# A change to a kernel

A Trainium2 kernel in raw Bass. Each change is traced through the code before it is run; then its result is given, and at the end why.

## The inputs

From the reference program:

~~~python
D_MODEL = 1024
BATCH = 1
SEQ = 1024
DEPTH = 1
DEC_BATCH = 8
DEC_SEQ = 1
PAST_LEN = 4096
PAGE_SIZE = 128
N_META = 16
SB_HEADS = 8
SB_HEAD_DIM = 64
SB_WIDTH = SB_HEADS * SB_HEAD_DIM
SB_BLOCK = 128
SB_SCALE = SB_HEAD_DIM ** -0.5
SB_BIAS_INIT = -6.0
HG_HEADS = 4
HG_DK = 128
HG_DV = 128
HG_KW = HG_HEADS * HG_DK
HG_VW = HG_HEADS * HG_DV
HG_CHUNK = 64
HG_SCALE = HG_DK ** -0.5
MIX_WIDTH = SB_WIDTH + HG_VW
IN_WIDTH = 3 * SB_WIDTH + 2 * HG_KW + 2 * HG_VW
SPLITS = (SB_WIDTH, 2 * SB_WIDTH, 3 * SB_WIDTH, 3 * SB_WIDTH + HG_KW,
          3 * SB_WIDTH + 2 * HG_KW, 3 * SB_WIDTH + 2 * HG_KW + HG_VW)
PEER_HEADS = 8
PEER_N_KEYS = 128
PEER_N_EXPERTS = PEER_N_KEYS * PEER_N_KEYS
PEER_QDIM = 256
PEER_HALF = PEER_QDIM // 2
PEER_TOPK = 16
PEER_BLOCK = 128
DN_ALPHA = (2.0 * DEPTH) ** 0.25
DN_BETA = (8.0 * DEPTH) ** -0.25
EPS = 1e-5
kernel_name = 'hymba_sb_hgrn2_peer_step'
F32 = jnp.float32
~~~

The reference program's inputs, by name, type and shape:

~~~text
x_prompt: float32 [1, 1024, 1024]
x_sample: float32 [8, 1, 1024]
cache_k: float32 [1, 320, 128, 8, 64]
cache_v: float32 [1, 320, 128, 8, 64]
state_hgrn: float32 [1, 8, 4, 128, 128]
page_table: int32 [8, 32]
meta_tokens: float32 [16, 1024]
emb_ln_g: float32 [1024]
emb_ln_b: float32 [1024]
w_in: float32 [1, 1024, 3584]
sb_bias: float32 [1, 8]
lb_param: float32 [2, 512]
sb_norm_g: float32 [1, 512]
hg_norm_g: float32 [1, 512]
w_out: float32 [1, 1024, 1024]
ln1_g: float32 [1, 1024]
ln1_b: float32 [1, 1024]
w_pq: float32 [1, 1024, 2048]
peer_sub_keys: float32 [1, 8, 2, 128, 128]
peer_u: float32 [1, 16384, 1024]
peer_v: float32 [1, 16384, 1024]
ln2_g: float32 [1, 1024]
ln2_b: float32 [1, 1024]
~~~

## The kernel

This version passes the check below. Parts that the changes do not touch are left out, as marked.

~~~python
import concourse.bass as bass
from concourse import mybir
from contextlib import ExitStack, contextmanager
F32 = mybir.dt.float32
I32 = mybir.dt.int32
U32 = mybir.dt.uint32
ALU = mybir.AluOpType
ACT = mybir.ActivationFunctionType
AX = mybir.AxisListType
P = 128
D = 1024
SEQ, N_META, N_SAMPLE = 1024, 16, 8
# ... lines 13 to 29 left out
PEER_HEADS, N_KEYS, TOPK, HALF = 8, 128, 16, 128
# ... lines 31 to 93 left out
TURN = 5
# ... lines 95 to 102 left out
def project_and_decode(nc, io, scr):
# ... lines 104 to 117 left out
    for i, c0 in enumerate(COL_ORDER):
        if c0 < Q_SB + SB_WIDTH:
            units += [("turned", i, c, r) for r in range(3) for c in range(2)]
        elif i in f_groups:
            heads = [(a, r) for a in range(2) for r in range(3)]
            units += [("f", i, *heads[0]), ("f", i, *heads[1])]
            for j in range(2, PAIR_ITEMS):
                units += [("f", i, *heads[j]), ("q", i + 1, *heads[j - 2])]
            units += [("q", i + 1, *heads[-2]), ("q", i + 1, *heads[-1])]
        elif i not in q_groups:
            units += [("rows", i, b, 0) for b in range(NB)]
    needs = [{"sample": 0, "turned": min(3 * u[3] + 3, NB - 1)}.get(u[0], NB - 1) for u in units]
# ... lines 130 to 205 left out
        later, after = sb("later", [P, GROUPS, SB_HEADS]), sb("after", [P, GROUPS, SB_HEADS])
# ... lines 207 to 842 left out
    proj, o_hg, H, C, R2 = scr["proj"], scr["o_hg"], HG_HEADS, CHUNK, PAIR_ROWS
# ... lines 844 to 961 left out
                    pe.wait_ge(S_ready, c)
                for h in range(H):
                    d = slice(h * HG_D, (h + 1) * HG_D)
                    ins = nc.tensor.matmul(ps_o[j][0:R2, d], qs[j][:, h, 0:R2], S[j][:, h, :], start=False, stop=True, skip_group_check=True)
                pe.drain().then_inc(o_ready, 1)
            pe.wait_ge(consts, 1)
            within(0)
            for c in range(N_PAIR):
                if c + 1 < N_PAIR:
                    within(c + 1)
                outputs(c)
        @block.scalar
        def _(act):
            for name, c0, r0, n in outs:
                act.dma_start(io[name], proj[r0:r0 + n, c0:c0 + SB_WIDTH]).then_inc(rows_out, 16)
            for c in range(N_PAIR + 1):
                if c < N_PAIR:
                    j = c % 2
                    act.wait_ge(k_turned, c + 1)
                    if c >= 2:
                        act.wait_ge(kv_ready, c - 1)
                    nc.scalar.copy(kn[j][:, :], ps_k[j][0:R2, :]).then_inc(kn_ready, 1)
                if c > 0:
                    w = c - 1
                    act.wait_ge(o_ready, w + 1)
                    if w >= 4:
                        act.wait_ge(o_stored[w % 4], 32 * (w // 4))
                    nc.scalar.copy(o[w % 4][:, :], ps_o[w % 2][0:R2, :]).then_inc(o_read, 1)
        @block.vector
        def _(dve):
            def mask(c):
                dve.wait_ge(a_ready, c + 1)
                if c >= 2:
                    dve.wait_ge(o_ready, c - 1)
                of_a = ps_a[c % 2][:, 0:2 * SECOND * H].rearrange("p (h t) -> p h t", h=H)
                nc.vector.tensor_tensor(both(score[c % 2][0:C, :, :]), both(of_a[0:C, :, :]), causal[0:C, :, :, :], ALU.mult).then_inc(score_ready, 1)
                nc.vector.tensor_tensor(score[c % 2][SECOND:R2, :, SECOND:R2], of_a[SECOND:R2, :, SECOND:R2],
                                        causal[SECOND:R2, :, 1, :], ALU.mult).then_inc(score_ready, 1)
            dve.wait_ge(consts, 1)
            dve.wait_ge(decay_loaded, 16)
            pairs = decay[:, :, :].rearrange("p (c a) h -> p c a h", a=2)
            nc.vector.tensor_tensor(decay2[:, :, :], pairs[:, :, 0, :], pairs[:, :, 1, :], ALU.mult)
            dve.drain()
            mask(0)
            for c in range(N_PAIR):
                if c + 1 < N_PAIR:
                    mask(c + 1)
                dve.wait_ge(kv_ready, c + 1)
                if c > 0:
                    dve.wait_ge(o_ready, c)
                for h in range(H):
                    nc.vector.scalar_tensor_tensor(out=S[(c + 1) % 2][:, h, :], in0=S[c % 2][:, h, :], scalar=decay2[:, c, h:h + 1],
                                                   in1=ps_kv[c % 2][:, h * HG_D:(h + 1) * HG_D], op0=ALU.mult, op1=ALU.add)
                dve.drain().then_inc(S_ready, 1)
R_TILES = 13
FB = SEQ // P
SAMPLE_BLOCK = FB
MIX_GROUPS = ((0,), (1, 2), (3, 4, 5), (6, 7, SAMPLE_BLOCK))
STEPS = FB * PEER_HEADS
SAMPLE_AFTER = 7 * PEER_HEADS
SAMPLE_ROUTE_STEP = 50
QUAD, QS = 32, 4
# ... lines 1024 to 1030 stand in the diff
        for n, t in enumerate(slots):
            attend.setdefault(first + n // each, []).append((g, t))
        for i, b in enumerate(MIX_GROUPS[g]):
            scale[scale_from + i] = b
        for hd in range(PEER_HEADS):
            score.setdefault(score_from + hd // per_step, []).append((g, hd))
    mix = {k + 1: b for k, b in scale.items()}
    turn = {k + 2: b for k, b in scale.items()}
    return scale, mix, turn, score, attend
ATT_LEAD, ATT_TRAIL = 3, 3
def attention_blocks(g):
    return [b for b in MIX_GROUPS[g] if b != SAMPLE_BLOCK]
def attention_tiles(g):
    top = attention_blocks(g)[-1]
    return [(pair, kb, s) for pair in range(SB_HEADS // 2) for kb in range(top, -2, -1) for s in range(2)]
def stream(nc, io, scr):
    o_sb, o_hg, proj, xn_scr, h_scr, score, tail = (scr[n] for n in ("o_sb", "o_hg", "proj", "xn", "h", "score", "tail"))
    u_rows, v_rows = io["peer_u"][0], io["peer_v"][0]
    K, H, NS, R = TOPK, PEER_HEADS, N_SAMPLE, R_TILES
    SCALE, MIX, TURN, SCORE, ATTEND = front_steps()
    TILES = [attention_tiles(g) for g in range(len(MIX_GROUPS))]
    TILE0 = [sum(len(t) for t in TILES[:g]) for g in range(len(MIX_GROUPS))]
    att_cols = lambda g: P * len(attention_blocks(g))
    PAIRS = SB_HEADS // 2
    LOAD_PAIR = {}
    for k, slots in ATTEND.items():
        for g, t in slots:
            per_pair = len(TILES[g]) // PAIRS
            if t >= 0 and t % per_pair == 0 and t // per_pair + 2 < PAIRS:
                LOAD_PAIR.setdefault(max(x for x in ATTEND if (g, t + per_pair - 2) in ATTEND[x]), []).append((g, t // per_pair + 2))
    for g in range(2, len(MIX_GROUPS)):
        LOAD_PAIR[min(x for x in ATTEND if ATTEND[x][0][0] == g) - 1] = [(g, 0), (g, 1)]
    SEEN_AT = 3 * SB_DIM
    GROUP_OF = {b: (g, i) for g, blocks in enumerate(MIX_GROUPS) for i, b in enumerate(blocks)}
    tokens = lambda b: NS if b == SAMPLE_BLOCK else P
    group_tokens = lambda g: sum(tokens(b) for b in MIX_GROUPS[g])
    stores_upto = lambda g: sum(len(MIX_GROUPS[x]) for x in range(g + 1))
    route_no = lambda k: k if k <= SAMPLE_ROUTE_STEP + 2 else k + 1
    SAMPLE_ROUTE_NO = SAMPLE_ROUTE_STEP + 3
    row_u = lambda k, s: (32 * k - K if k > 0 else 0) + (2 * H if k > SAMPLE_AFTER else 0) + s
    row_v = lambda k, s: (32 * k + 2 * K if k + 1 < STEPS else 32 * k + K) + (2 * H if k >= SAMPLE_AFTER else 0) + s
    row_su = lambda s: 32 * SAMPLE_AFTER + K + s
    row_sv = lambda s: 32 * SAMPLE_AFTER + K + H + s
    read_at = {H * b + H + 1: b for b in range(FB - 1) if H * (b + 1) != SAMPLE_AFTER}
    read_at[SAMPLE_AFTER + 1] = SAMPLE_BLOCK
    FREE = [k not in ATTEND and k not in MIX for k in range(STEPS)]
    H_COPY = [k for k in range(STEPS) if FREE[k] and (k % H == 0 or not FREE[k - 1])]
    copies_upto = lambda k: sum(c <= k for c in H_COPY)
    mixes_before = lambda k: 1 + sum(x < k for x in MIX)
    tiles_before = lambda k: TILE0[1] + sum(0 <= t < len(TILES[g]) for x in ATTEND if x < k for g, t in ATTEND[x])
    last_free = lambda k: max((x for x in range(k) if FREE[x]), default=-1)
    with ExitStack() as ctx:
        sb = lambda n, s, d=F32: ctx.enter_context(nc.sbuf_tensor("st_" + n, s, d))
        pb = lambda n, s: ctx.enter_context(nc.psum_tensor("st_" + n, s, F32))
        sem = ctx.enter_context(stage_semaphores(nc, "st_"))
        rows = [sb(f"rows{n}", [P, D]) for n in range(R)]
        w_out = sb("w_out", [P, DC, D])
        keysT = sb("keysT", [P, 2 * H, N_KEYS + 1])
        gain1, shift1, gain2, shift2 = (sb(n, [P, D]) for n in ("gain1", "shift1", "gain2", "shift2"))
        mix_gain = sb("mix_gain", [P, DC])
        ident = sb("ident", [P, P])
        KR = N_PROMPT
# ... lines 1093 to 1184 left out
        def _(sp):
            count = {"stores": 0}
            def load_inputs(b):
# ... lines 1188 to 1192 left out
                for pair in range(PAIRS):
                    sp.wait_ge(o_stored[pair], 16 * (GROUP_OF[b][0] + 1))
# ... lines 1195 to 1229 left out
            def load_scores(k):
# ... lines 1231 to 1233 left out
                sp.wait_ge(score_stored[hd], 16 * stores_upto(GROUP_OF[b][0]))
# ... lines 1235 to 1284 left out
            for k in range(STEPS):
                if k + 2 < STEPS:
# ... lines 1287 to 1289 left out
                for g, pair in LOAD_PAIR.get(k, ()):
                    load_pair(g, pair)
                for g, hd in SCORE.get(k + 1, ()):
                    load_w_pq(g, hd)
                if k % H == H - 1 and k + 1 < STEPS:
# ... lines 1295 to 1314 left out
        def _(pool):
# ... lines 1316 to 1363 left out
            for k in range(STEPS):
# ... lines 1365 to 1375 left out
            gather_values(STEPS - 1)
        @block.scalar
        def _(act):
# ... lines 1379 to 1398 left out
            def copy_hT(b):
                i, n = GROUP_OF[b][1], tokens(b)
# ... lines 1401 to 1407 left out
            def copy_scores(g, hd):
                q, N = g * H + hd, group_tokens(g)
                for p in range(2):
                    act.wait_ge(q_ready[p], q + 1)
                    if q > 0:
                        act.wait_ge(qT_used, q)
                    nc.scalar.copy(qT[:, p, 0:N], ps_q[p][:, 0:N])
                    nc.scalar.activation(sq[:, p, 0:N], ps_q[p][:, 0:N], ACT.Square)
                    act.drain().then_inc(qT_ready[p], 1)
                for i, b in enumerate(MIX_GROUPS[g]):
                    st, n = len(stores), tokens(b)
                    act.wait_ge(s_ready, st + 1)
                    if st >= 3:
                        old_g, old_hd = stores[st - 3]
                        act.wait_ge(score_stored[old_hd], 16 * stores_upto(old_g) if (g, hd) != (old_g, old_hd) else 0)
                    nc.scalar.copy(sc_out[st % 3][0:n, :], ps_s[0:n, 0:SCW])
                    nc.scalar.copy(q_stat[0:n, i, :, hd, :],
                                   ps_s[0:n, N_KEYS:N_KEYS + 2 * 130].rearrange("p (a b) -> p a b", a=2)[:, :, 0:2])
                    act.drain().then_inc(s_used, 1)
                    act.dma_start(score[b * H + hd, 0:n, :], sc_out[st % 3][0:n, :]).then_inc(score_stored[hd], 16)
                    stores.append((g, hd))
                act.sem_inc(stat_ready, 1)
# ... lines 1430 to 1452 left out
                    act.wait_ge(z_ready, T + 1)
                    nc.scalar.activation(soft_t[T % 4][0:nk, lo:W], z_t[T % 4][0:nk, lo:W], ACT.Abs)
                    act.drain()
                    nc.scalar.activation(soft_t[T % 4][0:nk, lo:W], soft_t[T % 4][0:nk, lo:W], ACT.Exp, scale=-1.0)
                    act.drain()
                    nc.scalar.activation(soft_t[T % 4][0:nk, lo:W], soft_t[T % 4][0:nk, lo:W], ACT.Ln, bias=1.0).then_inc(log_ready, 1)
                if 0 <= t + 3 < NT:
                    T, nk, lo, W, head = tile_of(g, t + 3)
                    act.wait_ge(logits_ready, T + 1)
                    if T >= 4:
                        act.wait_ge(x_ready, T - 3)
                    nc.scalar.activation(z_t[T % 4][0:nk, lo:W], ps_q[T % 2][0:nk, lo:W], ACT.Identity, bias=sb_bias[0:nk, head:head + 1]).then_inc(z_ready, 1)
                if 0 <= t < NT:
                    T, nk, lo, W, head = tile_of(g, t)
                    act.wait_ge(x_ready, T + 1)
                    nc.scalar.activation(wt_t[T % 3][0:nk, lo:W], wt_t[T % 3][0:nk, lo:W], ACT.Exp).then_inc(wt_ready, 1)
            def exps(k):
                r, j = route_no(k), k % 3
                act.wait_ge(best_ready, r + 1)
                nc.scalar.activation(soft[j][:, :], best[r % 2][:, :], ACT.Exp, bias=neg_best[r % 2][:, :], accum_out=e_sum[j][:, :])
                act.drain().then_inc(exp_ready, 1)
            def copy_h(k):
                b = k // H
                act.wait_ge(h_loaded[b % 2], 16 * (b // 2 + 1))
                act.wait_ge(dots_ready, k)
                act.wait_ge(mix_read, mixes_before(k))
                act.wait_ge(x_ready, tiles_before(k))
                for n in range(2):
                    nc.scalar.copy(ps_m[:, n * 512:(n + 1) * 512], h[b % 2][:, n * 512:(n + 1) * 512])
                act.drain().then_inc(h_copied, 1)
            def weights(k):
                act.wait_ge(dots_ready, k + 1)
                nc.scalar.activation(act_in[k % 2][:, :], act_in[k % 2][:, :], ACT.Gelu).then_inc(gelu_ready, 1)
            act.wait_ge(ident_ready, 1)
            act.wait_ge(bias_loaded, 16)
            act.preload_act_table_set("natural_log_exp_and_others")
            for t in range(-ATT_LEAD, len(TILES[0]) + ATT_TRAIL):
                attend(0, t)
            for n in range(4):
                act.wait_ge(t_ready, n + 1)
                src = ps_t[:, :].rearrange("p (n k) -> p n k", n=4)
                nc.scalar.copy(keysT[:, 4 * n:4 * n + 4:2, 0:N_KEYS], src[:, 0:4:2, :])
                nc.scalar.copy(keysT[:, 4 * n + 1:4 * n + 4:2, 1:N_KEYS + 1], src[:, 1:4:2, :])
                act.drain().then_inc(t_used, 1)
            turns["n"] = 4
            act.sem_inc(keys_ready, 1)
            act.wait_ge(consts, 1)
            measure(0)
            copy_mT(0)
            copy_hT(0)
            for hd in range(H):
                copy_scores(0, hd)
            exps(0)
            exps(1)
            for k in range(STEPS):
                if k in SCALE:
                    measure(SCALE[k])
                if k in TURN:
                    copy_hT(TURN[k])
                if k in MIX:
                    copy_mT(MIX[k])
                if k in ATTEND:
# ... lines 1515 to 1521 stand in the diff
                    copy_h(k + 1)
                if k + 2 < STEPS:
# ... lines 1524 to 1529 stand in the diff
                    nc.scalar.activation(s_soft[0:H * NS, :], best[r % 2][0:H * NS, :], ACT.Exp, bias=neg_best[r % 2][0:H * NS, :],
                                         accum_out=s_sum[0:H * NS, :])
                    act.drain().then_inc(exp_ready, 1)
                if k == SAMPLE_AFTER:
                    act.wait_ge(t_dots, 1)
                    nc.scalar.activation(t_act[:, :], t_act[:, :], ACT.Gelu).then_inc(t_gelu, 1)
        @block.tensor
        def _(pe):
            turns = {"n": 0}
            scored = {"n": 0}
            outputs = {"n": 0}
            mixed = {"n": 0}
            spreads = {"n": 0}
            def turn_four(src, c0):
                n = turns["n"]
                if n > 0:
                    pe.wait_ge(t_used, n)
                if outputs["n"] > 0:
                    pe.wait_ge(o_read, outputs["n"])
                for c in range(4):
                    ins = nc.tensor.transpose(ps_t[:, c * P:(c + 1) * P], src[:, (c0 + c) * P:(c0 + c + 1) * P], ident[:, :])
                turns["n"] = n + 1
                return ins
            def mix(b):
                pe.wait_ge(m_ready, b + 1)
                turn_four(m, 0).then_inc(t_ready, 1)
                turn_four(m, 4).then_inc(t_ready, 1)
                pe.drain().then_inc(m_turned, 1)
                pe.wait_ge(mT_ready, b + 1)
                pe.wait_ge(w_out_ready, 1)
                if b > 0:
                    pe.wait_ge(mix_read, b)
                    free = last_free(next(x for x in MIX if MIX[x] == b))
                    if free >= 0:
                        pe.wait_ge(dots_ready, free + 1)
                for n in range(2):
                    for c in range(DC):
                        ins = nc.tensor.matmul(ps_m[:, n * 512:(n + 1) * 512], mT[:, c, :], w_out[:, c, n * 512:(n + 1) * 512],
                                               start=(c == 0), stop=(c == DC - 1))
                ins.then_inc(mix_ready, 1)
                mixed["n"] += 1
            def warm(count):
                for _ in range(count):
                    nc.tensor.matmul(ps_q[0][:, :], ident[:, :], w_out[:, 0, 0:512], start=True, stop=True, skip_group_check=True)
            def attend(g, t):
                NT, per_pair = len(TILES[g]), len(TILES[g]) // PAIRS
                W, b0, top = att_cols(g), attention_blocks(g)[0], attention_blocks(g)[-1]
                if t == -ATT_LEAD:
                    if turns["n"] > 0:
                        pe.wait_ge(t_used, turns["n"])
                    if mixed["n"] > 0:
                        pe.wait_ge(mix_read, mixed["n"])
                    free = last_free(min((x for x in ATTEND if ATTEND[x][0] == (g, t)), default=0))
                    if free >= 0:
                        pe.wait_ge(dots_ready, free + 1)
                def place(n):
                    pair, kb, s = TILES[g][n]
                    return TILE0[g] + n, PAIRS * g + pair, kb, s, N_META if kb < 0 else P, max(kb - b0, 0) * P
                if 0 <= t - 2 < NT:
                    T, pc, kb, s, nk, lo = place(t - 2)
                    d0 = s * SB_DIM
                    pe.wait_ge(wt_ready, T + 1)
# ... lines 1592 to 1638 left out
            def score_head(g, hd):
                q, N = g * H + hd, group_tokens(g)
                pe.wait_ge(hT_ready, stores_upto(g))
                pe.wait_ge(w_loaded[q % 2], 16 * (q // 2 + 1))
                for p in range(2):
                    if q > 0:
                        pe.wait_ge(qT_ready[p], q)
                    for c in range(DC):
                        ins = nc.tensor.matmul(ps_q[p][:, 0:N], w_pq[q % 2][:, p, c, :], hT[:, c, 0:N],
                                               start=(c == 0), stop=(c == DC - 1))
                    ins.then_inc(q_ready[p], 1)
                pe.drain().then_inc(w_used, 1)
                for p in range(2):
                    pe.wait_ge(qT_ready[p], q + 1)
                for i, b in enumerate(MIX_GROUPS[g]):
                    n, t0, W = tokens(b), i * P, N_KEYS + 1
                    if scored["n"] > 0:
                        pe.wait_ge(s_used, scored["n"])
                    if spreads["n"] > 0:
                        pe.wait_ge(spread_read, spreads["n"])
                    for p in range(2):
                        nc.tensor.matmul(ps_s[0:n, p * W:(p + 1) * W], qT[:, p, t0:t0 + n], keysT[:, 2 * hd + p, :], start=True, stop=True)
                        ins = nc.tensor.matmul(ps_s[0:n, 2 * W + p:2 * W + p + 1], sq[:, p, t0:t0 + n], one[:, :], start=True, stop=True)
                    ins.then_inc(s_ready, 1)
                    scored["n"] += 1
                pe.drain().then_inc(qT_used, 1)
            def spread_both(k):
                n = spreads["n"]
                first, last = (0 if k + 1 < STEPS else K), (2 * K if k >= 0 else K)
                pe.wait_ge(s_used, scored["n"])
                pe.wait_ge(e_ready, min(k + 2, STEPS))
                if k >= 0:
                    pe.wait_ge(weight_ready, k + 1)
                    pe.wait_ge(spread_read, n)
                for j in range(QS):
                    ins = nc.tensor.matmul(ps_s[:, 2 * K * j + first:2 * K * j + last], pick_tokens[:, j, :], both[k % 2][:, first:last], start=True, stop=True)
                ins.then_inc(spread_ready, 1)
                spreads["n"] = n + 1
            def values(k):
                b, hd = k // H, k % H
                if hd == 0 and k > 0:
                    pe.wait_ge(y_read, k // H + (k >= SAMPLE_AFTER))
                pe.wait_ge(diag_ready, k + 1)
                for q in range(QS):
                    for c in range(2):
                        for j in range(QS):
                            n = row_v(k, QS * q + j)
                            if c == 0:
                                pe.wait_ge(row_loaded[n % R], 16 * (n // R + 1))
                            ins = nc.tensor.matmul(ps_y[j * QUAD:(j + 1) * QUAD, c * 512:(c + 1) * 512], diag[k % 2][:, QS * j + q, :],
                                                   rows[n % R][:, c * 512:(c + 1) * 512],
                                                   start=(hd == 0 and q == 0), stop=(hd == H - 1 and q == QS - 1), skip_group_check=True)
                            if c == 1:
                                ins.then_inc(row_used[n % R], 1)
                pe.drain().then_inc(v_done, 1)
            def sample_values():
                pe.wait_ge(y_read, SAMPLE_AFTER // H)
                pe.wait_ge(t_diag_ready, 1)
                for s in range(H):
                    n = row_sv(s)
                    pe.wait_ge(row_loaded[n % R], 16 * (n // R + 1))
                    for c in range(2):
                        ins = nc.tensor.matmul(ps_y[0:NS, c * 512:(c + 1) * 512], t_diag[:, s, :], rows[n % R][:, c * 512:(c + 1) * 512],
                                               start=(s == 0), stop=(s == H - 1), skip_group_check=True)
                    ins.then_inc(row_used[n % R], 1)
                pe.drain().then_inc(t_done, 1)
            pe.wait_ge(ident_ready, 1)
            pe.wait_ge(masks_ready, 1)
            for t in range(-ATT_LEAD, len(TILES[0]) + ATT_TRAIL):
                attend(0, t)
            pe.wait_ge(keys_centred, 1)
            for n in range(4):
                turn_four(keys[n // 2], 4 * (n % 2)).then_inc(t_ready, 1)
            pe.wait_ge(keys_ready, 1)
            pe.wait_ge(consts, 1)
            pe.wait_ge(w_out_ready, 1)
            warm(6)
            mix(0)
            warm(6)
            turn(0)
            for hd in range(H):
                score_head(0, hd)
                if hd == 4:
                    spread_both(-1)
            for k in range(STEPS):
                if k in TURN:
                    turn(TURN[k])
                if k in MIX:
# ... lines 1727 to 1736 stand in the diff
            values(STEPS - 1)
        @block.vector
        def _(dve):
            def scale(b):
                dve.wait_ge(sq_ready, b + 1)
                nc.vector.tensor_tensor(sums[:, :], sums[:, :], inv_n[:, :], ALU.mult)
                dve.drain()
                nc.vector.tensor_scalar(sums[:, :], sums[:, :], EPS, None, ALU.add)
                dve.drain()
                inverse_root(nc, dve, rms[:, :], sums[:, :], n_t[:, 0:5], n_bits[:, 0:5])
                if b > 0:
                    dve.wait_ge(m_turned, b)
                nc.vector.tensor_scalar(m[:, 0:512], in_sb[:, :], rms[:, 0:1], None, ALU.mult)
                for n in range(HG_HEADS):
                    c, d = slice(n * HG_D, (n + 1) * HG_D), slice(512 + n * HG_D, 512 + (n + 1) * HG_D)
                    nc.vector.scalar_tensor_tensor(out=m[:, d], in0=in_hg[:, c], scalar=rms[:, n + 1:n + 2], in1=gate[:, c],
                                                   op0=ALU.mult, op1=ALU.mult)
                dve.drain().then_inc(m_ready, 1)
                dve.sem_inc(in_used, 1)
            def layer_norm(x, n, gain, shift):
                layer_norm_stats(nc, dve, stats[0:n, :], mv[0:n, :], x)
                nc.vector.tensor_scalar(var[0:n, 0:1], mv[0:n, 1:2], EPS, None, ALU.add)
                dve.drain()
                inverse_root(nc, dve, rstd[0:n, 0:1], var[0:n, 0:1], n_t[0:n, 0:1], n_bits[0:n, 0:1])
                nc.vector.scalar_tensor_tensor(out=x, in0=x, scalar=mv[0:n, 0:1], in1=gain, op0=ALU.subtract, op1=ALU.mult)
                dve.drain()
                return nc.vector.scalar_tensor_tensor(out=x, in0=x, scalar=rstd[0:n, 0:1], in1=shift, op0=ALU.mult, op1=ALU.add)
            def first_norm(b):
                dve.wait_ge(xn_loaded, 16 * (b + 1))
                dve.wait_ge(mix_ready, b + 1)
                if b > 0:
                    dve.wait_ge(h_turned, b)
                    dve.wait_ge(h_stored, 16 * b)
                nc.vector.scalar_tensor_tensor(out=hst[:, :], in0=xn[:, :], scalar=DN_ALPHA, in1=ps_m[:, :], op0=ALU.mult, op1=ALU.add)
                dve.drain()
                dve.sem_inc(mix_read, 1)
                dve.sem_inc(xn_used, 1)
                layer_norm(hst[:, :], P, gain1[:, :], shift1[:, :])
                dve.drain().then_inc(h_ready, 1)
            def query_norms(g, heads):
                nb, h0, h1 = len(MIX_GROUPS[g]), heads[0], heads[-1] + 1
                cut = lambda t: t[:, 0:nb, h0:h1, :]
                dve.wait_ge(stat_ready, g * H + h1)
                s1, s2 = q_stat[:, 0:nb, 0, h0:h1, :], q_stat[:, 0:nb, 1, h0:h1, :]
                nc.vector.tensor_scalar(cut(q_mean), s1, 1.0 / HALF, None, ALU.mult)
                dve.drain()
                nc.vector.tensor_tensor(cut(q_mean), cut(q_mean), cut(q_mean), ALU.mult)
                dve.drain()
                nc.vector.scalar_tensor_tensor(out=cut(q_var), in0=s2, scalar=1.0 / HALF, in1=cut(q_mean), op0=ALU.mult, op1=ALU.subtract)
                dve.drain()
                nc.vector.tensor_scalar(cut(q_var), cut(q_var), 0.0, EPS, ALU.max, ALU.add)
                dve.drain()
                inverse_root(nc, dve, cut(q_rstd[g % 2]), cut(q_var), cut(q_t), cut(q_bits))
            def top16(vals, idx, x, tmp):
                nc.vector.max(vals[:, 0:8], x)
                dve.drain()
                nc.vector.max_index(idx[:, 0:8], vals[:, 0:8], x)
                nc.vector.match_replace(tmp, vals[:, 0:8], x, LOWEST)
                dve.drain()
                nc.vector.max(vals[:, 8:16], tmp)
                dve.drain()
                nc.vector.max_index(idx[:, 8:16], vals[:, 8:16], tmp)
# ... lines 1799 to 1834 left out
            def route(k):
                b, hd, r = k // H, k % H, route_no(k)
                g, i = GROUP_OF[b]
                choose(r, P, q_rstd[g % 2][:, i, hd, :])
                if k >= 4:
                    dve.wait_ge(v_done, k - 3)
                nc.vector.scalar_tensor_tensor(out=both[(k + 1) % 2][:, 0:K], in0=expert_f[:, 0, :], scalar=float(N_KEYS), in1=expert_f[:, 1, :],
                                               op0=ALU.mult, op1=ALU.add)
                dve.drain()
                nc.vector.tensor_copy(expert[k % 4][:, :], both[(k + 1) % 2][:, 0:K])
                dve.drain().then_inc(e_ready, 1)
            def value_inputs(k):
                x0, x1 = (0 if k + 1 < STEPS else QS), (2 * QS if k >= 0 else QS)
                part = ps_s[:, 0:2 * K * QS].rearrange("p (j x r) -> p j x r", j=QS, r=QS)[:, :, x0:x1, :]
                dve.wait_ge(spread_ready, k + 2)
                nc.vector.tensor_tensor(spread[:, :, x0:x1, :], part,
                                        own_slot[:, :].unsqueeze(1).unsqueeze(1).broadcast_to([P, QS, x1 - x0, QS]), ALU.mult)
                dve.drain().then_inc(spread_read, 1)
                nc.vector.tensor_reduce(own_both[:, :, x0:x1], spread[:, :, x0:x1, :], AX.X, ALU.add)
                dve.drain()
                if k >= 0:
                    if k >= 2:
                        dve.wait_ge(v_done, k - 1)
                    nc.vector.tensor_tensor(diag[k % 2][:, :, :].rearrange("p (j x) t -> p j x t", j=QS),
                                            own_token[:, :].unsqueeze(1).unsqueeze(1).broadcast_to([P, QS, QS, QUAD]),
                                            own_both[:, :, QS:2 * QS].unsqueeze(3).broadcast_to([P, QS, QS, QUAD]), ALU.mult)
                    dve.drain().then_inc(diag_ready, 1)
                if k + 1 < STEPS:
                    nc.vector.tensor_copy(expert_v[(k + 1) % 4][:, :].rearrange("p (j x) -> p j x", j=QS), own_both[:, :, 0:QS])
                    dve.drain().then_inc(ev_ready, 1)
            def route_sample():
                r, n = SAMPLE_ROUTE_NO, H * NS
                dve.wait_ge(sc_loaded[r % 2], 16 * (r // 2 + 8))
                s1 = sc[r % 2][0:n, N_KEYS:N_KEYS + 2]
                s2 = sc[r % 2][0:n, 2 * N_KEYS + 2:2 * N_KEYS + 4]
                v = var[0:n, 0:2]
                nc.vector.tensor_scalar(rstd[0:n, 0:2], s1, 1.0 / HALF, None, ALU.mult)
                dve.drain()
                nc.vector.tensor_tensor(rstd[0:n, 0:2], rstd[0:n, 0:2], rstd[0:n, 0:2], ALU.mult)
                dve.drain()
                nc.vector.scalar_tensor_tensor(out=v, in0=s2, scalar=1.0 / HALF, in1=rstd[0:n, 0:2], op0=ALU.mult, op1=ALU.subtract)
                dve.drain()
                nc.vector.tensor_scalar(v, v, 0.0, EPS, ALU.max, ALU.add)
                dve.drain()
                inverse_root(nc, dve, rstd[0:n, 2:4], v, n_t[0:n, 0:2], n_bits[0:n, 0:2])
                top_keys(r, n, 0)
                choose(r, n, rstd[0:n, 2:4])
                nc.vector.scalar_tensor_tensor(out=s_expert[0:n, :], in0=expert_f[0:n, 0, :], scalar=float(N_KEYS), in1=expert_f[0:n, 1, :],
                                               op0=ALU.mult, op1=ALU.add)
                dve.drain()
            def sample_gates():
                n = H * NS
                dve.wait_ge(exp_ready, SAMPLE_ROUTE_NO + 1)
                nc.vector.reciprocal(s_sum[0:n, :], s_sum[0:n, :])
                dve.drain()
                nc.vector.tensor_scalar(s_soft[0:n, :], s_soft[0:n, :], s_sum[0:n, :], None, ALU.mult)
                dve.drain().then_inc(tail_ready, 1)
            def dot(n, hb, out):
                dve.wait_ge(row_loaded[n % R], 16 * (n // R + 1))
                nc.vector.tensor_tensor_reduce(out=rows[n % R][:, :], in0=rows[n % R][:, :], in1=hb, scale=1.0, scalar=0.0,
                                               op0=ALU.mult, op1=ALU.add, accum_out=out).then_inc(row_used[n % R], 1)
            def dots(k):
                b = k // H
                if k % H == 0:
                    dve.wait_ge(h_loaded[b % 2], 16 * (b // 2 + 1))
                if FREE[k]:
                    dve.wait_ge(h_copied, copies_upto(k))
# ... lines 1902 to 1908 stand in the diff
                            read_sums(k // H - 1 + (k > SAMPLE_AFTER), read_at[k])
                    for g, t in slots[s * len(slots) // (K - 2):(s + 1) * len(slots) // (K - 2)]:
                        attend(g, t)
                dve.drain().then_inc(dots_ready, 1)
            def attend(g, t):
                NT, b0, W = len(TILES[g]), attention_blocks(g)[0], att_cols(g)
                def place(n):
                    pair, kb, s = TILES[g][n]
                    return TILE0[g] + n, s, N_META if kb < 0 else P, max(kb - b0, 0) * P
                if 0 <= t + 1 < NT:
                    T, s, nk, lo = place(t + 1)
                    dve.wait_ge(log_ready, T + 1)
                    out = soft_t[T % 4]
                    nc.vector.scalar_tensor_tensor(out=out[0:nk, lo:W], in0=z_t[T % 4][0:nk, lo:W], scalar=0.0, in1=out[0:nk, lo:W],
                                                   op0=ALU.max, op1=ALU.add).then_inc(soft_ready, 1)
                if 0 <= t < NT:
                    T, s, nk, lo = place(t)
                    dve.wait_ge(run_ready, T + 1)
                    if T >= 3:
                        dve.wait_ge(wt_used, T - 2)
                    out = wt_t[T % 3]
                    nc.vector.tensor_tensor(out[0:nk, lo:W], z_t[T % 4][0:nk, lo:W], ps_m[0:nk, s * 512 + lo:s * 512 + W],
                                            ALU.subtract).then_inc(x_ready, 1)
            def weights(k):
                dve.wait_ge(exp_ready, route_no(k) + 1)
                nc.vector.reciprocal(e_inv[:, :], e_sum[k % 3][:, :])
                dve.wait_ge(gelu_ready, k + 1)
                dve.drain()
                nc.vector.scalar_tensor_tensor(out=both[k % 2][:, K:2 * K], in0=act_in[k % 2][:, :], scalar=e_inv[:, :], in1=soft[k % 3][:, :],
                                               op0=ALU.mult, op1=ALU.mult)
                dve.drain().then_inc(weight_ready, 1)
            def read_sums(n, b):
                if n > 0:
                    dve.wait_ge(y_stored, 16 * n)
                if b == SAMPLE_BLOCK:
                    dve.wait_ge(t_done, 1)
                    nc.vector.scalar_tensor_tensor(out=y[0:NS, :], in0=h_rep[0:NS, :], scalar=DN_ALPHA, in1=ps_y[0:NS, :], op0=ALU.mult, op1=ALU.add)
                    dve.drain().then_inc(y_read, 1)
                else:
                    dve.wait_ge(v_done, H * (b + 1))
                    nc.vector.scalar_tensor_tensor(out=y[:, :], in0=h[b % 2][:, :], scalar=DN_ALPHA, in1=ps_y[:, :], op0=ALU.mult, op1=ALU.add)
                    dve.drain().then_inc(y_read, 1)
                    dve.sem_inc(h_used, 1)
            def second_norm(b):
                n = tokens(b)
                layer_norm(y[0:n, :], n, gain2[0:n, :], shift2[0:n, :])
                dve.drain().then_inc(y_ready, 1)
            for t in range(-ATT_LEAD, len(TILES[0]) + ATT_TRAIL):
                attend(0, t)
            dve.wait_ge(keys_loaded, 32)
            for j in range(2):
                kv = keys[j][:, :].rearrange("k (n c) -> k n c", n=H)
                mean = key_mean[:, H * j:H * j + H]
                nc.vector.tensor_reduce(mean, kv, AX.X, ALU.add)
                dve.drain()
                nc.vector.tensor_scalar(mean, mean, 1.0 / HALF, None, ALU.mult)
                dve.drain()
                nc.vector.tensor_tensor(kv, kv, mean.unsqueeze(2).broadcast_to([P, H, HALF]), ALU.subtract)
            dve.drain().then_inc(keys_centred, 1)
            dve.wait_ge(consts, 1)
            nc.vector.tensor_copy(iota16[:, :], iota_i[:, :])
            dve.wait_ge(w_out_loaded, 32)
            for c in range(DC):
                nc.vector.tensor_scalar(w_out[:, c, :], w_out[:, c, :], mix_gain[:, c:c + 1], None, ALU.mult)
            dve.drain().then_inc(w_out_ready, 1)
            scale(0)
            dve.wait_ge(norms_loaded, 64)
            first_norm(0)
            query_norms(0, (0, 1))
            best_keys(0, 0)
            route(0)
            value_inputs(-1)
            best_keys(1, 0)
            route(1)
            for k in range(STEPS):
                dots(k)
                if k + 2 < STEPS:
# ... lines 1986 to 1993 stand in the diff
                if k == SAMPLE_ROUTE_STEP:
                    route_sample()
                if k == SAMPLE_ROUTE_STEP + 1:
                    sample_gates()
                if k == SAMPLE_ROUTE_STEP + 5:
                    dve.wait_ge(tail_loaded, 16 * 3 * K)
                    nc.vector.tensor_copy(te[:, :], te_f[:, :])
                    dve.drain().then_inc(te_ready, 1)
                if k in read_at:
                    second_norm(read_at[k])
                if k in SCALE:
                    scale(SCALE[k])
                if k in MIX:
                    first_norm(MIX[k])
                if k == SAMPLE_AFTER:
                    read_sums(SAMPLE_AFTER // H - 1, SAMPLE_AFTER // H - 1)
                    for s in range(H):
                        dot(row_su(s), h_rep[:, :], t_act[:, s:s + 1])
                    dve.drain().then_inc(t_dots, 1)
                    dve.wait_ge(t_gelu, 1)
                    nc.vector.tensor_tensor(t_weight[:, :], t_act[:, :], tg[:, :], ALU.mult)
                    dve.drain()
                    nc.vector.tensor_tensor(t_diag[:, :, :], own[:, :].unsqueeze(1).broadcast_to([P, H, NS]),
                                            t_weight[:, :].unsqueeze(2).broadcast_to([P, H, NS]), ALU.mult)
                    dve.drain().then_inc(t_diag_ready, 1)
                    second_norm(SAMPLE_AFTER // H - 1)
            value_inputs(STEPS - 1)
            read_sums(FB, FB - 1)
            second_norm(FB - 1)
PHASES = 9
def hybrid_step(nc, io, scr):
    stages = (project_and_decode, hgrn_steps, stream)
    for stage in stages[:PHASES]:
        stage(nc, io, scr)
_OUTS = [("y_prompt", (1, SEQ, D)), ("y_sample", (N_SAMPLE, 1, D)),
         ("k_prompt", (1, 1, N_PROMPT, SB_HEADS, SB_DIM)), ("v_prompt", (1, 1, N_PROMPT, SB_HEADS, SB_DIM)),
         ("s_prompt", (1, 1, HG_HEADS, HG_D, HG_D)),
         ("k_sample", (1, N_SAMPLE, 1, SB_HEADS, SB_DIM)), ("v_sample", (1, N_SAMPLE, 1, SB_HEADS, SB_DIM)),
         ("s_sample", (1, N_SAMPLE, HG_HEADS, HG_D, HG_D))]
_VIEWS = {"k_prompt": (N_PROMPT, SB_WIDTH), "v_prompt": (N_PROMPT, SB_WIDTH), "k_sample": (N_SAMPLE, SB_WIDTH),
          "v_sample": (N_SAMPLE, SB_WIDTH), "y_prompt": (SEQ, D), "y_sample": (N_SAMPLE, D),
          "s_prompt": (HG_HEADS, HG_D, HG_D), "s_sample": (N_SAMPLE, HG_HEADS, HG_D, HG_D)}
_SCRATCH = [("xn", (MIX_ROWS, D)), ("proj", (MIX_ROWS, IN_WIDTH)), ("o_sb", (MIX_ROWS, SB_WIDTH)),
            ("o_hg", (MIX_ROWS, HG_WIDTH)), ("h", (NB * P, D)), ("score", (NB * PEER_HEADS, P, SCW)),
            ("factors", (HG_HEADS, P, N_CHUNK * 4 * CHUNK)), ("decay", (P, N_CHUNK * HG_HEADS)), ("qT", (SB_HEADS // 2, P, ROWS)), ("kT", (SB_HEADS // 2, P, ROWS)), ("o_heads", (N_SAMPLE * SB_HEADS, SB_WIDTH)), ("tail", (2, PEER_HEADS * N_SAMPLE, TOPK))]
_KIND = "Internal"
def kernel(**inputs):
    import numpy as _np
    import concourse.bacc as _bacc
    from concourse import mybir as _mybir
    from concourse.bass_utils import run_bass_kernel_spmd as _run
    nc = _bacc.Bacc("TRN2", target_bir_lowering=False, num_devices=1)
    arrays, io, scr = {}, {}, {}
    for name, a in inputs.items():
        a = _np.ascontiguousarray(a)
        arrays[f"in_{name}"] = a
        io[name] = nc.dram_tensor(f"in_{name}", a.shape, _mybir.dt.from_np(a.dtype), kind="ExternalInput").ap()
    w_pq = _np.reshape(inputs["w_pq"][0], (DC, P, PEER_HEADS, 2, HALF)).transpose(2, 1, 3, 0, 4)
    mix_gain = _np.concatenate([inputs["sb_norm_g"][0], inputs["hg_norm_g"][0]])
    laid_out = {"w_pq_heads": _np.reshape(w_pq, (PEER_HEADS, P, 2 * DC * HALF)),
                "mix_gain": _np.reshape(mix_gain, (DC, P)).transpose(1, 0)}
    for name, a in laid_out.items():
# ... lines 2056 to 2064 left out
    return tuple(_np.reshape(r.results[0][f"out_{name}"], shape) for name, shape in _OUTS)
~~~

## The check

Each version is built for the chip and then run in the instruction-level simulator with its race detector on. The run must end, and the outputs must be finite and agree with the reference within bounds. A version can fail by a data race, a semaphore race, a deadlock, NaN or inf, wrong values, a read of memory that it has not written, or a refusal by the build. The simulator fills memory that was never written with NaN and refuses most reads of bytes that still belong to an earlier tile.

## Change 1, to the kernel above

~~~diff
--- before.py
+++ after.py
@@ -1024,7 +1024,7 @@
 SCW = 2 * N_KEYS + 4
 def front_steps():
     scale, score, attend = {}, {}, {}
-    plan = {1: (0, 3, 3, 6, 4), 2: (8, 7, 15, 20, 1), 3: (28, 9, 37, 42, 1)}
+    plan = {1: (0, 3, 3, 6, 2), 2: (10, 7, 17, 22, 1), 3: (30, 11, 41, 46, 1)}
     for g, (first, steps, scale_from, score_from, per_step) in plan.items():
         slots = range(-ATT_LEAD, len(attention_tiles(g)) + ATT_TRAIL)
         each = -(-len(slots) // steps)
@@ -1515,7 +1515,7 @@
                     act.preload_act_table_set("natural_log_exp_and_others")
                 for g, t in ATTEND.get(k, ()):
                     attend(g, t)
-                for g, hd in SCORE.get(k, ()):
+                for g, hd in SCORE.get(k, ())[:1]:
                     copy_scores(g, hd)
                 weights(k)
                 if k + 1 in H_COPY and k not in MIX:
@@ -1524,6 +1524,8 @@
                     exps(k + 2)
                 if k + 1 in H_COPY and k in MIX:
                     copy_h(k + 1)
+                for g, hd in SCORE.get(k, ())[1:]:
+                    copy_scores(g, hd)
                 if k == SAMPLE_ROUTE_STEP:
                     r = SAMPLE_ROUTE_NO
                     act.wait_ge(best_ready, r + 1)
@@ -1727,10 +1729,13 @@
                     mix(MIX[k])
                 for g, t in ATTEND.get(k, ()):
                     attend(g, t)
-                for g, hd in SCORE.get(k, ()):
+                heads = SCORE.get(k, ())
+                for g, hd in heads[:1]:
                     score_head(g, hd)
                 if k > 0:
                     values(k - 1)
+                for g, hd in heads[1:]:
+                    score_head(g, hd)
                 spread_both(k)
                 if k == SAMPLE_AFTER:
                     sample_values()
@@ -1902,7 +1907,7 @@
                 slots = ATTEND.get(k, ())
                 for s in range(K):
                     dot(row_u(k, s), ps_m[:, :] if FREE[k] else h[b % 2][:, :], act_in[k % 2][:, s:s + 1])
-                    if s == 3:
+                    if s == 9:
                         if k > 0:
                             value_inputs(k - 1)
                         if k in read_at:
@@ -1986,8 +1991,9 @@
                     best_keys(k + 2, 0)
                 if k == 0:
                     query_norms(0, tuple(range(2, H)))
-                if k in SCORE:
-                    query_norms(SCORE[k][0][0], tuple(hd for g, hd in SCORE[k]))
+                b, hd = divmod(k + 2, H)
+                if k + 2 < STEPS and GROUP_OF[b][0] > 0 and GROUP_OF[b][1] == 0:
+                    query_norms(GROUP_OF[b][0], (hd,))
                 if k + 2 < STEPS:
                     route(k + 2)
                 weights(k)
~~~

### Trace

1. Hunks in order.
- `plan`: group 1 scores 2 heads per step from 6; group 2 moves to attention 10, scale 17, scores 22; group 3 moves to attention 30 (11 steps), scale 41, scores 46. This shifts every SCALE, MIX, TURN, SCORE and ATTEND key, and with them `FREE`, `H_COPY` and `LOAD_PAIR`.
- Scalar: only the first head of a step is copied before `weights(k)`.
- Scalar: later heads are copied after `exps(k + 2)` and `copy_h`, and before the sample-route wait.
- Tensor: the first head is scored before `values(k - 1)`, the rest between it and `spread_both(k)`. These touch `ps_q`, `ps_s`, `qT`, `s_used` and `spread_read`.
- Vector `dots`: `value_inputs(k - 1)` and `read_sums` move from s == 3 to s == 9.
- Vector main loop: `query_norms` is called one head at a time, for head `(k+2) % 8` of the first block of groups 1 to 3.

2. Step tables. Group 1 scores heads (0,1) at 6, (2,3) at 7, (4,5) at 8, (6,7) at 9. Group 2 has tiles 4·7·2 = 56, slots 62, `each` = 9, so attention runs at 10..16; SCALE 17,18,19; MIX 18..20; TURN 19..21; SCORE 22..29. Group 3 has 4·9·2 = 72 tiles, 78 slots, `each` = ceil(78/11) = 8, so attention runs at 30..39 with 40 left over; SCALE 41,42,43; MIX 42..44; TURN 43..45; SCORE 46..53, one head per step.

3. Is a prompt head scored before its route? `route(k + 2)` at k = 6 needs block 1 head 0, scored at 6. At k = 7, head 1 was scored at 6; at k = 13, head 7 was scored at 9. Block 3 starts at step 24, so k = 22 wants head 0, scored at 22, and k = 29 wants head 7, scored at 29. Block 6 starts at 48: k = 46 wants head 0, scored at 46. All meet exactly.

4. Are the norms ready? `query_norms(g, (hd,))` waits `stat_ready, g * H + h1`; for g = 1, hd = 0 that is 9. Scalar issues `act.sem_inc(stat_ready, 1)` once per head after `act.drain()`, so the ninth comes from the first head of step 6, ahead of `weights(6)`. The second blocks (4, 7, 2) reuse `q_rstd[g % 2]`, computed over `0:nb`. Group 0 keeps its k = 0 call because `GROUP_OF[b][0] > 0` excludes it. `q_stat` of group 1 is last read at k = 13 and next written at 22.

5. Do the two-head steps lock up? At k = 6 Scalar does head 0, `weights(6)`, `exps(8)`, head 1. `exps(8)` needs `best_ready` 9 from `route(8)`, which needs only head 0. Tensor's `score_head(1, 1)` waits `qT_ready[p], q` with q = 9, met by head 0's copy. It then waits for head 1's own copy, which follows `exps(8)`. Vector's `weights(6)` needs `gelu_ready` 7, issued before `exps(8)`. `spread_both(6)` waits `s_used` and then `weight_ready` 7, both reachable. No circle is found here.

6. Is `ps_s` safe with scoring after `values`? `score_head` waits `spread_read, spreads["n"]` before writing, and `spread_both` waits `s_used, scored["n"]`. Both orders remain.

7. Does s == 9 starve the 13-row ring? `row_u(k, s)` is 32k-16+s and `row_v(k - 1, s)` is 32k+s. Row u(k,9) = 32k-7 needs the slot of row 32k-20, which is a v(k-2) row. `values(k - 2)` consumes it in Tensor step k-1, using `diag` made in `dots(k - 1)`. That is earlier than `dots(k)`, so the move closes. The gather code is left out.

8. `ps_m` around step 40: FREE[40] holds and FREE[39] does not, so 40 is in `H_COPY`. `copy_h(40)` waits `dots_ready, 40`, `mix_read` and `x_ready, tiles_before(40)`. `mix(6)` at 42 waits `dots_ready, last_free + 1` = 42. These hold.

9. The sample route did not move: `SAMPLE_ROUTE_STEP = 50` is outside the diff. What does it need? The sample block belongs to group 3, `(6, 7, SAMPLE_BLOCK)`, and `route_sample` covers `n = H * NS` rows, all 8 heads. Its wait is `dve.wait_ge(sc_loaded[r % 2], 16 * (r // 2 + 8))` with r = 53, so 16·34 on slot 1. The odd routes 1..51 give 26 loads; the other 8 are the sample's, matching the eight heads.

10. Who writes those sample rows? Only `copy_scores(3, hd)`, through `act.dma_start(score[b * H + hd, 0:n, :], ...)` with `score_stored[hd]`. Under the old plan the eight heads were done in steps 42..49, before step 50. Now heads 0..4 are done by step 50, and heads 5, 6, 7 fall in steps 51, 52, 53.

11. Can Scalar run ahead to 51? At k = 50 it executes `if k == SAMPLE_ROUTE_STEP:` and `act.wait_ge(best_ready, r + 1)`, that is 54. Routes 0..52 account for 53; the 54th is `route_sample`'s own choice on Vector. Scalar therefore stops at step 50, before `copy_scores(3, 5)`. Even without that wait, `copy_scores(3, 6)` sits after `weights(51)`, which needs `dots_ready` 52, and Vector issues that only after leaving step 50.

12. The circle: Vector in `route_sample` waits for sample loads of heads 5..7; those loads need `score_stored` of these heads; Scalar must copy them in steps 51..53; Scalar waits in step 50 for Vector's `best_ready`. Tensor can compute head 5 in `ps_q`, but its `qT_ready` wait also hangs on Scalar.

13. One link is unseen: the sync engine's sample load is in left-out lines. The printed counterpart `load_scores` has `sp.wait_ge(score_stored[hd], 16 * stores_upto(GROUP_OF[b][0]))`, for group 3 sixteen times 9. Its three stores per head include the sample block. A load without such a wait would instead fetch unwritten score rows, so either way the version breaks; the guarded form is the pattern shown.

14. Weighing: steps 3 to 8 give no earlier fault on the prompt path. The finding of steps 9 to 12 is a dependency cycle independent of timing, first met at step 50. The forecast is a deadlock, with a race or a read of unwritten scores as the small alternative should the hidden load lack its wait.

Verdict before the run: it deadlocks (chance of passing: 3 in 100).

### Result

The version deadlocked.

~~~text
DeadlockException: Deadlock detected!
simulate(): machine quiescent with 8 timeline(s) still parked — deadlock:
  Core 0: SP waits for ACT, ACT waits for DVE, DVE waits for SP.
  Core 0: SP is stuck at I-5989 (DMACopy, kernel.py:1241): st_score_stored5 (Sem140) is 96 and must be >= 144. ACT I-18047 (DMACopy, kernel.py:1427) would add 16, but comes 14 instructions after I-18030, where ACT is stuck; 2 more instructions would add to it.
  Core 0: ACT is stuck at I-18030 (Activation, kernel.py:1532): st_best_ready (Sem151) is 53 and must be >= 54. DVE I-33283 (Drain, just before kernel.py:1823) would add 1, but comes 64 instructions after I-33217, where DVE is stuck; 11 more instructions would add to it.
  Core 0: DVE is stuck at I-33217 (TensorScalarPtr, kernel.py:1876): st_sc_loaded1 (Sem149) is 496 and must be >= 544. SP I-5989 (DMACopy, kernel.py:1241) would add 16, but SP is stuck at it; 7 more instructions would add to it.
  Core 0: PE is stuck at I-24367 (EventSemaphore, just before kernel.py:1649): st_w_loaded1 (Sem125) is 224 and must be >= 240. SP I-5995 (DMACopy, kernel.py:1207) would add 16, but comes 3 instructions after I-5989, where SP is stuck; 1 more instruction would add to it.
  Core 0: PL is stuck at I-12836 (RegisterMove, just before kernel.py:1357): st_row_used4 (Sem171) is 124 and must be >= 125. PE I-24442 (Matmult, kernel.py:1690) would add 1, but comes 58 instructions after I-24367, where PE is stuck; 34 more instructions woul
~~~

## Trying a fix

Step 12 found this circle: `st_score_stored5` stays at 96 below 144, `st_sc_loaded1` at 496 below 544, `st_best_ready` at 53 below 54. Group 3 must finish scoring before step 50; two heads per step from 46 ends at 49 and respects `TURN` at 45.

~~~diff
--- before.py
+++ after.py
@@ -1025,5 +1025,5 @@
 def front_steps():
     scale, score, attend = {}, {}, {}
-    plan = {1: (0, 3, 3, 6, 2), 2: (10, 7, 17, 22, 1), 3: (30, 11, 41, 46, 1)}
+    plan = {1: (0, 3, 3, 6, 2), 2: (10, 7, 17, 22, 1), 3: (30, 11, 41, 46, 2)}
     for g, (first, steps, scale_from, score_from, per_step) in plan.items():
         slots = range(-ATT_LEAD, len(attention_tiles(g)) + ATT_TRAIL)
~~~

Scalar now copies heads 6 and 7 in step 49, ahead of its `best_ready` wait, so all eight sample stores can reach 144. Steps 46..49 repeat the two-head pattern that already ran at 6..9, at the same positions modulo 8. The new risks are three blocks per head instead of two, the left-out weight loads, and a fault after step 50 that the deadlock hid. They look small. Chance of passing: 87 in 100.

The patched version passed the check.

The run confirms that the patched version no longer deadlocks and agrees with the reference; the patched version was not run on a chip. The patch cures the fault. It gives up group 3's spread of one head per step. "Group 3 must finish scoring before step 50" is too strict: by the printed lines a head scored in step 50 is still copied ahead of Scalar's wait. The risk named in the weight loads rested on left-out lines.

## Why change 1 failed

The rule comes from the code: a producer must not sit behind a wait that its own consumer meets only after it has consumed what is still to be produced. `route_sample` is pinned by `SAMPLE_ROUTE_STEP` and needs all eight heads, so every sample copy has to precede Scalar's wait in that step. Before the change, score steps 42 to 49 protected these lines.

A chip would be harmed too (not run): the waits are the program's own semaphores, and the Trainium skill's page on debugging hangs names unsatisfiable semaphore waits as a cause.

The trace in hindsight. The forecast was right; steps 9 to 11 decided it, with the circle of step 12.

Step 12 is false in "Tensor can compute head 5 in `ps_q`": PE stopped at the weight load of q = 29, which is head 5.

Step 1's "This shifts every SCALE, MIX, TURN, SCORE and ATTEND key" is false for group 1: its attention, scale, mix and turn steps stay, and only its score steps change, from 6 and 7 to 6 to 9.

Step 7's "Row u(k,9) = 32k-7" fails at k = 0, where it is 9, and for k above 56, where it is 32k+9. For k above 56 its two general formulas are also 16 too low: `row_u(k, s)` is 32k+s and `row_v(k - 1, s)` is 32k+16+s. Its "which is a v(k-2) row" fails at k = 57 (row 1820, `row_sv(4)`) and at k = 1 (row 12, `row_u(0, 12)`).

Step 3's "All meet exactly" is false for group 1: heads 1 to 7 are one to four steps early.

Step 13 rested on left-out lines; the message settles that SP's sample load does wait on `score_stored`.

To carry over. When a schedule table moves producer steps, check every consumer pinned to a fixed step constant, and recompute the last producer step against it, counting the waits on each engine that sit between them.
